# A change to a kernel

A Trainium2 kernel in raw Bass for eight cores. Each change is traced through the code before it is run; then its result is given, and at the end why.

## The inputs

From the reference program:

~~~python
D_MODEL = 1024
BATCH = 8
SEQ = 2048
DEPTH = 2
DEC_BATCH = 128
DEC_SEQ = 8
PAST_LEN = 16384
PAGE_SIZE = 128
MIX_WIDTH = D_MODEL
POOL_WIDTH = MIX_WIDTH // 2
CONV_WIDTH = MIX_WIDTH - POOL_WIDTH
POOL_WINDOWS = (2, 4, 8, 16)
N_POOL_GROUPS = len(POOL_WINDOWS)
POOL_GC = POOL_WIDTH // N_POOL_GROUPS
POOL_BUF = max(POOL_WINDOWS) - 1
CONV_K = 3
CONV_BUF = CONV_K - 1
N_CONV_HEADS = 8
D_FF = 4 * D_MODEL
PLE_DIM = 256
IN_COLS = POOL_WIDTH + 3 * CONV_WIDTH
EPS = 1e-6
kernel_name = "hybrid_pool_shortconv_decoder_step"
def setup_inputs(seed: int = 0) -> dict:
    key = jax.random.key(seed)
    ks = jax.random.split(key, 24)
    n = lambda k, s, sc=1.0: jax.random.normal(k, s, jnp.float32) * sc
    return {
        "x_prompt": n(ks[0], (BATCH, SEQ, D_MODEL)),
        "x_sample": n(ks[1], (DEC_BATCH, DEC_SEQ, D_MODEL)),
        "state_pool": n(ks[2], (DEPTH, DEC_BATCH, POOL_BUF, POOL_WIDTH)),
        "state_conv": n(ks[3], (DEPTH, DEC_BATCH, CONV_BUF, CONV_WIDTH)),
        "p_prompt": n(ks[4], (DEPTH, BATCH, SEQ, PLE_DIM)),
        "p_sample": n(ks[5], (DEPTH, DEC_BATCH, DEC_SEQ, PLE_DIM)),
        "norm_mix": 1.0 + n(ks[6], (DEPTH, D_MODEL), 0.05),
        "w_in": n(ks[7], (DEPTH, D_MODEL, IN_COLS), D_MODEL ** -0.5),
        "pool_w": n(ks[8], (DEPTH, N_POOL_GROUPS, POOL_GC, POOL_GC), POOL_GC ** -0.5),
        "pool_scale": 1.0 + n(ks[9], (DEPTH, POOL_WIDTH), 0.1),
        "conv_w": n(ks[10], (DEPTH, CONV_K, CONV_WIDTH), CONV_K ** -0.5),
        "conv_b": n(ks[11], (DEPTH, CONV_WIDTH), 0.02),
        "w_out": n(ks[12], (DEPTH, MIX_WIDTH, D_MODEL), MIX_WIDTH ** -0.5),
        "norm_mlp": 1.0 + n(ks[13], (DEPTH, D_MODEL), 0.05),
        "w_up": n(ks[14], (DEPTH, D_MODEL, D_FF), D_MODEL ** -0.5),
        "w_down": n(ks[15], (DEPTH, D_FF, D_MODEL), D_FF ** -0.5),
        "norm_ple": 1.0 + n(ks[16], (DEPTH, D_MODEL), 0.05),
        "w_ple_gate": n(ks[17], (DEPTH, D_MODEL, D_MODEL), D_MODEL ** -0.5),
        "w_ple_proj": n(ks[18], (DEPTH, PLE_DIM, D_MODEL), PLE_DIM ** -0.5),
        "norm_f": 1.0 + n(ks[19], (D_MODEL,), 0.05),
    }
~~~

## The kernel

This version passes the check below. Parts that the changes do not touch are left out, as marked.

~~~python
import numpy as np
from contextlib import ExitStack
import concourse.bass as bass
import concourse.mybir as mybir
from concourse.bass_utils import run_bass_kernel_spmd
F32 = mybir.dt.float32
BF16 = mybir.dt.bfloat16
AF = mybir.ActivationFunctionType
ALU = mybir.AluOpType
NCORES = 8
D = 1024
KT = 8
SEQ = 2048
NS = 128
NSEQ = 16
DSEQ = 8
DEPTH = 2
# ... lines 18 to 20 left out
POOL_BUF = 15
# ... lines 22 to 25 left out
TW = [512, 512, 512, 512, 128]
TOFF = [0, 512, 1024, 1536, 2048]
NTOK = SEQ + NS
NT = 5
SMP = 4
NSLOT = 9
# ... lines 32 to 38 left out
def by_tile():
    return [(c, t) for grp in ([0, SMP], [1], [2], [3]) for c in range(KT) for t in grp]
# ... lines 41 to 52 stand in the diff
    for c in range(4):
        woven += [(c, 1), (2 * c, SMP), (2 * c + 1, SMP)]
    return alone(0) + woven + alone(1)[4:] + alone(2) + alone(3)
def arrival():
    order = []
# ... lines 58 to 69 left out
    return shared(nm) and k in ((1, 3, 5) if nm[2] == 2 else (1, 4, 6))
def weight_blocks():
    out = []
    for l in range(DEPTH):
        for half in range(2):
# ... lines 75 to 81 stand in the diff
BLOCK_NO = {b: i for i, b in enumerate(BLOCKS)}
def block_of(key):
    kind, l = key[0], key[1]
    if kind == "in":
        part, g = key[2], key[3]
# ... lines 87 to 92 stand in the diff
def gathers(nm):
    return nm[2] != SMP and nm[:2] != ("mix", 0) and nm != ("fin", DEPTH - 1, 3)
# ... lines 95 to 97 left out
    return nm in (("mix", 1, SMP), ("fin", DEPTH - 1, SMP))
class Plan:
    def __init__(self):
        self.now, self.later, self.n = 0.0, [], 0
        self.bank, self.prior, self.held = {}, {}, set()
        self.next_bank, self.occupant = 0, [None] * 8
        self.steps = {}
        self.at = None
        self.slot, self.loads, self.slot_user, self.free = {}, {}, [None] * NSLOT, [True] * NSLOT
        self.before_load = {}
        self.issued, self.limit = 4, 4
        self.sums, self.rooted, self.waiting = {}, {}, {}
        self.lay_out()
    def take_bank(self, key, hold=False):
        while self.next_bank in self.held:
            self.next_bank = (self.next_bank + 1) % 8
        b = self.next_bank
        self.next_bank = (b + 1) % 8
        self.bank[key], self.prior[key], self.occupant[b] = b, self.occupant[b], key
        if hold:
            self.held.add(b)
        if key[0] in ("in", "out", "up", "down", "gate", "ple"):
            self.slot_user[self.slot[block_of(key)]] = key
        return b
    def more(self, limit=None):
        if limit is not None:
            self.limit = limit
        while self.issued < min(self.limit, len(BLOCKS)) and any(self.free):
            s = self.free.index(True)
# ... lines 127 to 133 stand in the diff
            self.free[self.slot[blk]] = True
            self.more()
    def put(self, *step):
        self.steps.setdefault(self.at, []).append(step)
# ... lines 138 to 156 left out
    def unit(self, key, t, n=KT):
        self.at = key
        self.advance(n * (TW[t] / 2400.0 + 0.0025))
    def follow(self, nm, k, wait, lag, pace, gap=1.5, then=None, head=None, slow=0.0):
        t = nm[2]
        gathered = gathers(nm)
        def square():
            self.put("sq", nm, k)
            if bunched(nm):
                if k == KT - 1:
                    self.after(lag, lambda: stat(None))
            elif reduced(nm):
                if k == KT - 1:
                    self.after(0.3, reduce)
            elif gathered:
                self.after(0.3, add)
            else:
                self.after(lag, lambda: stat(k))
        def add():
            self.put("add", nm, k)
            if k == KT - 1:
                self.after(8.7 + slow, lambda: stat(None))
# ... lines 179 to 215 left out
        self.after(wait, square)
    def lay_out(self):
        for i in range(4):
# ... lines 219 to 236 stand in the diff
    def first_half(self):
        def take(key, b):
            self.bank[key], self.prior[key], self.occupant[b] = b, self.occupant[b], key
# ... lines 240 to 257 left out
        self.at = ("first", "lead", 1)
# ... lines 259 to 263 left out
        self.at = ("first", "end", 1)
# ... lines 265 to 272 left out
        self.next_bank = 3
        self.at = ("in", 0, "b", 1, 3)
# ... lines 275 to 278 left out
        for half in in_halves(l):
# ... lines 280 to 291 left out
    def folds(self, l):
        def one(i):
            for gp in range(2):
                self.take_bank(("fold", l, i, gp))
# ... lines 296 to 318 stand in the diff
            joined = ("fin" if last else "mix", l if last else l + 1, 1) if t == SMP else None
            nm = ("fin", l, t) if last else ("mix", l + 1, t)
            self.take_bank(("gate", l, c, t))
            self.take_bank(("ple", l, c, t))
            if last:
                later = t == 3 and on_pool(c, t)
                pace = {SMP: 0.5, 1: 1.1, 2: 1.3, 3: 0.6}.get(t, 2.0)
                self.follow(nm, c, 4.4 if later else 3.0, 3.5 if t == 3 else 4.5, pace, gap=1.0 if t == 3 else 1.5, then="store", head=joined)
            else:
                pace = 0.9 if t == SMP else 2.4 if t == 3 else 2.0
                self.follow(nm, c, 3.0, 4.5, pace, gap=10.0 if t == 3 else 1.5, head=joined,
                            slow=3.0 if t == 3 else 0.0)
            self.unit(("gate", l, c, t), t, 10)
            if c % 2 and t == 3:
                self.done_with(("gate", l, c // 2))
                if c == KT - 1:
                    self.done_with(("ple", l, 0))
PLAN = Plan()
def norm_column(nm):
    return {"mix": V_NMIX + nm[1] * 8, "mlp": V_NMLP + nm[1] * 8, "ple": V_NPLE + nm[1] * 8, "fin": V_NF}[nm[0]]
class Signal:
    def __init__(self, nc, es, name, known, by=1):
        self.sem, self.name, self.by, self.n = es.enter_context(nc.semaphore(name)), name, by, 0
        self.known, self.seen = None if known is None else known[name], {}
    def up(self, key=None):
        self.n += self.by
        self.seen[key] = self.n
        return self.by
    def at(self, key):
        return 1 if self.known is None else self.known[key]
def program(known):
    nc = bass.Bass("TRN2", target_bir_lowering=False)
    dt_in = lambda name, shape: nc.dram_tensor(name, shape, F32, kind="ExternalInput").ap()
# ... lines 352 to 354 left out
    sp_in = dt_in("sp_in", [DEPTH, 128, 4, NSEQ * POOL_BUF])
    sc_in = dt_in("sc_in", [128, DEPTH, 4, NSEQ * CONV_BUF])
    p_in = dt_in("p_in", [DEPTH, 128, 2, NTOK])
# ... lines 358 to 371 left out
    plan = PLAN
    bank, steps, loads = plan.bank, plan.steps, plan.loads
    es = ExitStack()
    with es:
        sb = lambda name, shape, dt: es.enter_context(nc.sbuf_tensor(name, shape, dt))
        h = [sb(f"h{t}", [128, KT, TW[t]], F32) for t in range(NT)]
        xn = [sb(f"xn{t}", [128, KT, TW[t]], BF16) for t in range(NT)]
        fm_all = sb("fm", [128, KT * NTOK], BF16)
        fm = [fm_all[:, KT * TOFF[t]:KT * (TOFF[t] + TW[t])].rearrange("p (k n) -> p k n", k=KT) for t in range(NT)]
        ring = sb("ring", [128, NSLOT, KT * 256], BF16)
        pE = sb("pE", [128, 2176], F32)
        pT = pE[:].bitcast(BF16).rearrange("p (k n) -> p k n", k=2)
        sqf = sb("sqf", [128, 3, 512], F32)
        sqa = sb("sqa", [128, 2, 512], BF16)
        EH = sb("EH", [128, 4, NSEQ * POOL_BUF], F32)
# ... lines 387 to 397 left out
        arena = sb("arena", [128, 2600], F32)
        ps = [es.enter_context(nc.psum_tensor(f"ps{i}", [128, 512], F32)) for i in range(8)]
        af = lambda off, n: arena[:, off:off + n]
        E_T = [pE[:, i * 528:(i + 1) * 528] for i in range(4)]
# ... lines 402 to 408 stand in the diff
        stage = fm_all[:, KT * TOFF[3] + 6 * 512:KT * TOFF[3] + 8 * 512].bitcast(F32)
        first_sq = [sqf[:, i, :].bitcast(BF16)[:, j * 512:j * 512 + 512] for j in range(2) for i in range(3)]
        first_sq += [fm[t][:, k, :] for t in (2, 3) for k in (2, 3)]
        made = []
        def signal(name, by=1):
# ... lines 414 to 422 stand in the diff
        vec_in, cvh_in, eh_load, pw_in, p_load = [signal(n, 16) for n in ("vec_in", "cvh_in", "eh_load", "pw_in", "p_load")]
        st_npp, st_ncp, st_nps, st_ncs = [signal(n, 16) for n in ("st_npp", "st_ncp", "st_nps", "st_ncs")]
        st_y = [signal(f"st_y{i}", 16) for i in range(4)]
        vcol = lambda c: vec[:, c:c + 1]
        stored_before = {SMP: 0, 2: SMP, 3: 1}
        root_copy = {2: Z_T, 3: EH[:].rearrange("p a b -> p (a b)")[:, 0:512]}
# ... lines 429 to 434 stand in the diff
            name, l, t = nm
# ... lines 436 to 442 stand in the diff
            kind = key[0]
            if kind == "in":
                _, l, part, g, t = key
                if part == "u":
                    return cE, (l, g, t)
                if part == "c":
                    return cCV, (l, g, t)
# ... lines 450 to 457 stand in the diff
                _, l, c, t = key
                return (prod, (l, c, t)) if on_pool(c, t) else (hres, ("gate", l, c, t))
            if kind == "fold":
# ... lines 461 to 464 left out
        def square_place(nm, k):
            odd = gathered.index(nm) % 2
            if k == 0:
                return 2 if odd else 0
            return ((1, 0) if odd else (1, 2))[(k - 1) % 2]
# ... lines 470 to 474 left out
        u_turns, c_turns = [], []
# ... lines 476 to 488 left out
        u_before = lambda x: u_turns[u_at[x] - 4] if u_at[x] >= 4 else None
        c_before = lambda x: c_turns[c_at[x] - 2] if c_at[x] >= 2 else None
        c_last = lambda x: c_turns[c_at[x] - 1] if c_at[x] >= 1 else None
# ... lines 492 to 499 stand in the diff
        p_turns = {u: i for i, u in enumerate(p_keys)}
        last_in = lambda l: (l, 3, 3)
        def tensor_program(e):
            def bank_free(key):
                prior = plan.prior[key]
                if prior is not None and prior[0] != "warm":
                    s, at = read_by(prior)
                    e.wait_ge(s.sem, s.at(at))
            def weights_in(key, cc):
                blk = block_of(key)
                s = slot_in[plan.slot[blk]]
                e.wait_ge(s.sem, s.at(blk))
                if cc and BLOCK_NO[blk] < 4:
                    e.wait_ge(late_in[BLOCK_NO[blk]].sem, late_in[BLOCK_NO[blk]].at(blk))
            def product(key, cc, act, t, ready=None, n=KT):
                b, tw, blk = bank[key], TW[t], block_of(key)
                bank_free(key)
                for k in range(n):
                    if ready:
                        ready(k)
                    mm = e.matmul(ps[b][:, 0:tw], lhsT=wcol(blk, cc, k), rhs=act[t][:, k, :], start=k == 0, stop=k == n - 1)
                mm.then_inc(full.sem, full.up(key))
# ... lines 522 to 590 left out
            def lead(t, order):
                for i, k in order:
                    key = ("in", 0, PARTS[i], 0, t)
                    if k == 0:
                        bank_free(key)
                        if t == 0:
                            weights_in(key, 0)
                    if i == 0:
                        e.wait_ge(xnd.sem, xnd.at((("mix", 0, t), k)))
# ... lines 600 to 605 stand in the diff
                first_sums(("mix", 0, 0), k, k + 2)
                warm(1 + k // 2, (8, 8, 8, 30)[k // 2])
# ... lines 608 to 628 left out
            for l in range(DEPTH):
# ... lines 630 to 638 left out
                for c, t in by_tile():
                    key = ("out", l, c, t)
                    if t == 0:
                        e.wait_ge(fold.sem, fold.at(("fold", l, c // 2, 1)))
                    def mixed(k, t=t, c=c):
                        if c == 0:
                            if k < 4:
                                e.wait_ge(win.sem, win.at((l, k, t)))
                            else:
                                e.wait_ge(tap.sem, tap.at(("y", l, k - 4, t)))
                    product(key, c % 2, fm, t, mixed)
                    behind(key)
                for q in range(4):
                    for c, t in up_order(q):
                        key = ("up", l, q, c, t)
                        if t == 0 and c % 2 == 0:
# ... lines 655 to 668 stand in the diff
                    if t in (0, SMP) and c % 2 == 0:
                        weights_in(key, 0)
                    product(key, c % 2, xn, t, normed(("ple", l, t)) if c == 0 else None)
                    bank_free(key2)
                    if (c, t) == (0, 0):
                        weights_in(key2, 0)
                        e.wait_ge(p_load.sem, p_load.at(l))
                    for kk in range(2):
                        mm = e.matmul(ps[bank[key2]][:, 0:TW[t]], lhsT=ring[:, plan.slot[("ple", l, 0)], kk * D + c * 128:kk * D + c * 128 + 128],
# ... lines 678 to 681 left out
        def scalar_program(e):
            def take_root(nms):
                for nm in nms:
                    b, tw = bank[("stat", nm)], TW[nm[2]]
                    e.wait_ge(full.sem, full.at(("stat", nm, KT - 1 if nm[:2] == ("mix", 0) else None)))
                    e.activation(out=ps[b][:, 0:tw], in_=ps[b][:, 0:tw], func=AF.Ln, scale=1.0 / D, bias=EPS).then_inc(root.sem, root.up(("ln", nm)))
                for nm in nms:
                    b, tw = bank[("stat", nm)], TW[nm[2]]
                    e.wait_ge(root.sem, root.at(("ln", nm)))
                    if shared(nm):
                        if nm[2] == 3:
                            e.wait_ge(st_nps.sem, st_nps.at(DEPTH - 1))
                        e.activation(out=root_copy[nm[2]], in_=ps[b][:, 0:tw], func=AF.Exp, scale=-0.5).then_inc(root.sem, root.up(("copy", nm)))
                        e.wait_ge(root.sem, root.at(("copy", nm)))
                    e.activation(out=ps[b][:, 0:tw], in_=ps[b][:, 0:tw], func=AF.Exp, scale=-0.5).then_inc(root.sem, root.up(nm))
            def behind(key):
# ... lines 698 to 704 stand in the diff
                            e.activation(out=sqs[:, k, :], in_=h[t][:, k, :], func=AF.Square).then_inc(sq.sem, sq.up((nm, k)))
                            continue
                        if not gathers(nm):
                            if k == 0:
                                e.wait_ge(full.sem, full.at(("gate", DEPTH - 1, KT - 1, 0)))
                            e.activation(out=xn[0][:, k, :], in_=h[t][:, k, :], func=AF.Square).then_inc(sq.sem, sq.up((nm, k)))
                            continue
# ... lines 712 to 718 stand in the diff
                        nm, k = step[1], step[2]
                        y = yt[nm[2] % 2][:, k, :]
                        e.wait_ge(rooted.sem, rooted.at((nm, k)))
                        e.activation(out=y, in_=y, func=AF.Identity, scale=vcol(norm_column(nm) + k)).then_inc(scaled.sem, scaled.up((nm, k)))
                    elif step[0] == "fold":
                        _, l, i, gp = step
                        e.wait_ge(full.sem, full.at(step))
                        e.activation(out=ring[:, plan.slot[("out", l, i)], gp * 512:gp * 512 + 512], in_=ps[bank[step]][:], func=AF.Copy).then_inc(fold.sem, fold.up(step))
# ... lines 727 to 739 left out
            def copy_u(x):
                l, g, t = x
                b, tw = bank[("in", l, "u", g, t)], TW[t]
# ... lines 743 to 820 left out
            for l in range(DEPTH):
# ... lines 822 to 831 left out
                                behind(("in", l, "v", g, t))
                                behind(("in", l, "b", g, t))
# ... lines 834 to 860 stand in the diff
                        e.activation(out=root_copy[3][:, 0:1], in_=invcnt[:, 0:1], func=AF.Ln).then_inc(root.sem, root.up("tables"))
                    behind(key)
            behind("end")
        def vector_program(e):
            def apply(nm, k):
                name, l, t = nm
                b, tw = bank[("stat", nm)], TW[t]
# ... lines 868 to 878 left out
            def behind(key):
                for step in steps.get(key, ()):
                    if step[0] == "apply" and not applied_on_pool(step[1], step[2]):
                        apply(step[1], step[2])
                    elif step[0] == "sum":
                        nm = step[1]
                        e.wait_ge(sq.sem, sq.at((nm, KT - 2)))
                        e.tensor_reduce(out=ssum7, in_=sqs[:, 0:KT - 1, :].rearrange("p k n -> p n k"), axis=mybir.AxisListType.X, op=ALU.add).then_inc(summed.sem, summed.up())
                        e.wait_ge(sq.sem, sq.at((nm, KT - 1)))
                        e.wait_ge(summed.sem, summed.n)
                        e.tensor_tensor(out=ssum[:], in0=ssum7, in1=sqs[:, KT - 1, :], op=ALU.add).then_inc(summed.sem, summed.up(nm))
# ... lines 890 to 962 left out
            def scale_pool_w(l, src):
                e.wait_ge(pw_in.sem, pw_in.at(l))
                for g in range(4):
                    e.tensor_scalar(out=pwb[:, g, :], in0=src[:, g * 128:(g + 1) * 128], scalar1=vcol(V_PSC + l * 4 + g), scalar2=0.5 if g == 0 else 1.0,
                                    op0=ALU.mult, op1=ALU.mult).then_inc(pws.sem, pws.up(l))
# ... lines 968 to 1009 left out
            for l in range(DEPTH):
# ... lines 1011 to 1022 left out
                def residual(key, c, t):
# ... lines 1024 to 1042 stand in the diff
                    G = G_T[g_turns[key] % 2][:, 0:tw]
                    e.wait_ge(sig.sem, sig.at(key))
                    e.wait_ge(full.sem, full.at(("ple", l, c, t)))
                    if on_pool(c, t):
                        i = p_turns[key]
                        if i >= 2:
                            e.wait_ge(hpool.sem, hpool.at(p_keys[i - 2][1:]))
                        e.tensor_tensor(out=TMP_T[i % 2][:, 0:tw], in0=G, in1=ps[b2][:, 0:tw], op=ALU.mult).then_inc(prod.sem, prod.up((l, c, t)))
# ... lines 1051 to 1056 left out
        def gpsimd_program(e):
            def load(blk):
                kind, l, i = blk
                s = plan.slot[blk]
                user = plan.before_load[blk]
# ... lines 1062 to 1069 left out
            def behind(key):
                for step in steps.get(key, ()):
                    if step[0] == "add" and step[2]:
                        nm, k = step[1], step[2]
                        n = gathered.index(nm)
                        acc = sqf[:, square_place(nm, 0), :]
                        e.wait_ge(sq.sem, sq.at((nm, k)))
                        if k > 1:
                            e.wait_ge(add.sem, add.at((nm, k - 1)))
                        out = acc
                        if k == KT - 1:
                            out = sqa[:, n % 2, :]
                            if n >= 2:
                                e.wait_ge(full.sem, full.at(("stat", gathered[n - 2], None)))
                        e.tensor_tensor(out=out, in0=acc, in1=sqf[:, square_place(nm, k), :], op=ALU.add).then_inc(add.sem, add.up((nm, k)))
                    elif step[0] == "apply" and applied_on_pool(step[1], step[2]):
                        nm, k = step[1], step[2]
                        t = nm[2]
                        s = st_y[2 * (t % 2) + k // 4]
# ... lines 1089 to 1096 stand in the diff
                if was:
                    e.wait_ge(win.sem, win.at(was))
                if l == 1 and u_at[x] - u_at[(1, 0, 0)] < 4:
                    e.wait_ge(full.sem, full.at(("ple", 0, 7, 3)))
                if t == SMP:
                    if g == 0:
                        e.wait_ge(eh_load.sem, eh_load.at(l))
# ... lines 1104 to 1163 left out
            for cc in range(2):
                for i in range(4):
                    o = slice(cc * KT * 128, (cc + 1) * KT * 128)
                    _, l, n = BLOCKS[i]
# ... lines 1168 to 1177 left out
            for l in range(DEPTH):
                for half in in_halves(l):
                    for grp in in_groups(l):
                        for g in (2 * half, 2 * half + 1):
# ... lines 1182 to 1184 left out
                            for t in grp:
# ... lines 1186 to 1189 left out
                                    keep_sum((l, g, t))
                                behind(("in", l, "v", g, t))
# ... lines 1192 to 1207 stand in the diff
                        e.wait_ge(prod.sem, prod.at((l, c, t)))
                        e.tensor_tensor(out=h[t][:, c, :], in0=h[t][:, c, :], in1=TMP_T[p_turns[key] % 2][:, 0:TW[t]], op=ALU.add).then_inc(hpool.sem, hpool.up((l, c, t)))
                    behind(key)
            behind("end")
        def sync_program(e):
# ... lines 1213 to 1229 left out
            def behind(key):
                for step in steps.get(key, ()):
                    if step[0] == "store":
                        store_y(step[1])
# ... lines 1234 to 1243 left out
            for l in range(DEPTH):
                for g in range(4):
                    e.wait_ge(kE.sem, kE.at((l, g, 3)))
                e.dma_start(out=npp[l], in_=carryE[:, :, 1:POOL_BUF + 1]).then_inc(st_npp.sem, st_npp.up(l))
                e.wait_ge(kCV.sem, kCV.at((l, 3, 3)))
                e.dma_start(out=ncp[l], in_=carryCV[:]).then_inc(st_ncp.sem, st_ncp.up(l))
                e.wait_ge(eh_out.sem, eh_out.at((l, 3, SMP)))
# ... lines 1251 to 1260 stand in the diff
            for s in [st_npp, st_ncp, st_nps, st_ncs] + st_y:
                e.wait_ge(s.sem, s.n)
        block = es.enter_context(nc.Block())
        @block.tensor
        def _(e):
            tensor_program(e)
        @block.scalar
        def _(e):
            scalar_program(e)
        @block.vector
        def _(e):
            vector_program(e)
        @block.gpsimd
        def _(e):
            gpsimd_program(e)
        @block.sync
        def _(e):
            sync_program(e)
    return nc, {s.name: s.seen for s in made}
def build():
    _, counts = program(None)
# ... lines 1282 to 1318 left out
    R = res.results
# ... lines 1320 to 1328 left out
~~~

## The check

Each version is built for the chip and then run in the instruction-level simulator with its race detector on. The run must end, and the outputs must be finite and agree with the reference within bounds. A version can fail by a data race, a semaphore race, a deadlock, NaN or inf, wrong values, a read of memory that it has not written, or a refusal by the build. The simulator fills memory that was never written with NaN and refuses most reads of bytes that still belong to an earlier tile.

## Change 1, to the kernel above

~~~diff
--- before.py
+++ after.py
@@ -41,12 +41,38 @@
 def by_column():
     return [(c, t) for c in range(KT) for t in range(NT)]
 def up_order(q):
+    rest = [(c, t) for j in range(0 if q else 2, 4) for t in (0, 1, SMP, 2, 3) for c in (2 * j, 2 * j + 1)]
     if q:
-        return by_column()
-    return [(c, t) for wave in ([0, SMP, 1], [2], [3]) for c in range(4) for t in wave] + \
-           [(c, t) for c in range(4, KT) for t in range(NT)]
-def down_order(q):
-    return by_tile() if q == 3 else by_column()
+        return rest
+    return [(c, t) for wave in ([0, SMP, 1], [2], [3]) for c in range(4) for t in wave] + rest
+PAIRS = ((0, 1), (2, 3))
+PRODUCTS = (1, 5, 6, 2, 7, 3, 4)
+CHAIN = {1: "a", 6: "a", 7: "a", 4: "a", 5: "b", 3: "b", 2: "e"}
+ADDED_TO = {1: (0, 0), 2: (0, 0), 6: (0, 1), 3: (0, 1), 4: (1, 0), 5: (1, 1), 7: (1, 1)}
+COMPLETES = {2: (0, 0), 3: (0, 1), 4: (1, 0), 7: (1, 1)}
+SUM_OF = {5: 1, 6: 2, 7: 3, 3: 4}
+def down_keys(l, q):
+    out = []
+    for pr in range(2):
+        for two in ((0, 1), (2, 3)):
+            out += [("prod", l, q, pr, mp, i) for i in PRODUCTS for mp in two]
+        if pr == 0:
+            out += [("down", l, q, c, SMP) for c in range(KT)]
+    return out
+def completed(key):
+    if key[0] == "down":
+        return key[3], key[4]
+    _, l, q, pr, mp, i = key
+    if i not in COMPLETES:
+        return None
+    dm, dt = COMPLETES[i]
+    return 2 * mp + dm, PAIRS[pr][dt]
+def completing(l, q):
+    return {completed(key): key for key in down_keys(l, q) if completed(key)}
+def feature(nm, k):
+    if nm[0] != "ple" or nm[2] == SMP:
+        return k
+    return [c for c, t in (completed(key) for key in down_keys(nm[1], 3) if completed(key)) if t == nm[2]][k]
 def gate_order(l):
     alone = lambda t: [(c, t) for c in range(KT)]
     woven = []
@@ -75,7 +101,9 @@
             out += [("in", l, part * 2 + half) for part in (0, 2, 3, 1)]
         out += [("out", l, i) for i in range(4)]
         for q in range(4):
-            out += [("up", l, q * 4 + i) for i in range(4)] + [("down", l, q * 4 + i) for i in range(4)]
+            out += [("up", l, q * 4 + i) for i in range(4)]
+            out += [("sum", l, j) for j in range(1, 5)] if q == 0 else []
+            out += [("down", l, q * 4 + i) for i in range(4)]
         out += [("ple", l, 0)] + [("gate", l, i) for i in range(4)]
     return out
 BLOCKS = weight_blocks()
@@ -87,6 +115,8 @@
         return ("in", l, {"u": 0, "b": 1, "c": 2, "v": 3}[part] * 2 + g // 2)
     if kind in ("up", "down"):
         return (kind, l, key[2] * 4 + key[3] // 2)
+    if kind == "prod":
+        return ("down", l, key[2] * 4 + key[4])
     if kind == "ple":
         return ("ple", l, 0)
     return (kind, l, key[2] // 2)
@@ -127,7 +157,8 @@
             blk = BLOCKS[self.issued]
             self.slot[blk], self.free[s] = s, False
             self.before_load[blk] = self.slot_user[s]
-            self.loads.setdefault(self.at, []).append(blk)
+            if blk[0] != "sum":
+                self.loads.setdefault(self.at, []).append(blk)
             self.issued += 1
     def done_with(self, *blks):
         for blk in blks:
@@ -219,18 +250,10 @@
             self.slot[BLOCKS[i]], self.free[i] = i, False
         for l in range(DEPTH):
             self.in_stage(l)
-            self.res_stage("out", l, None, by_tile(), "mlp", 0.6)
+            self.out_stage(l)
             for q in range(4):
                 self.up_stage(l, q)
-                if q == 3:
-                    self.res_stage("down", l, q, down_order(q), "ple", 1.7)
-                else:
-                    for c, t in down_order(q):
-                        key = ("down", l, q, c, t)
-                        self.take_bank(key)
-                        self.unit(key, t)
-                        if t == SMP and c % 2:
-                            self.done_with(block_of(key))
+                self.down_stage(l, q)
             self.gate_stage(l)
         self.at = "end"
         self.drain()
@@ -296,23 +319,48 @@
                 self.put("fold", l, i, gp)
         for i in range(4):
             self.after(2.0 + 2.5 * i, lambda i=i: one(i))
-    def res_stage(self, kind, l, q, order, norm, pace3):
-        for c, t in order:
-            key = (kind, l, c, t) if q is None else (kind, l, q, c, t)
+    def out_stage(self, l):
+        for c, t in by_tile():
+            key = ("out", l, c, t)
             self.take_bank(key)
-            self.follow((norm, l, t), c, 0.0, 5.0, pace3 if t == 3 else 1.0)
+            self.follow(("mlp", l, t), c, 0.0, 5.0, 0.6 if t == 3 else 1.0)
             self.unit(key, t)
             if t == 3 and c % 2:
                 self.done_with(block_of(key))
     def up_stage(self, l, q):
-        for c, t in up_order(q):
+        for i, (c, t) in enumerate(up_order(q)):
             key = ("up", l, q, c, t)
             self.take_bank(key)
             self.unit(key, t)
             if q == 0 and (c, t) == (3, 3):
                 self.done_with(("up", l, 0), ("up", l, 1))
-            elif t == SMP and c % 2 and (q or c > 3):
+            elif t == 3 and c % 2 and (q or c > 3):
                 self.done_with(block_of(key))
+            if i >= len(up_order(q)) - 20 and i % 5 == 4:
+                self.put("sums", l, q, 3 - (len(up_order(q)) - 1 - i) // 5)
+    def down_stage(self, l, q):
+        done = {t: 0 for t in range(NT)}
+        for key in down_keys(l, q):
+            small = key[0] == "down"
+            if small:
+                self.take_bank(key)
+            else:
+                _, _, _, pr, mp, i = key
+                if i in (1, 5, 2):
+                    self.take_bank(("chain", l, q, pr, mp, CHAIN[i]))
+                self.slot_user[self.slot[block_of(key)]] = key
+                if i in SUM_OF:
+                    self.slot_user[self.slot[("sum", l, SUM_OF[i])]] = key
+            self.at = key
+            if q == 3 and completed(key):
+                c, t = completed(key)
+                self.follow(("ple", l, t), done[t], 0.0, 5.0, 1.7 if t == 3 else 1.0)
+                done[t] += 1
+            self.unit(key, SMP if small else 0, KT if small else 4)
+            if not small and pr == 1 and i == 4:
+                self.done_with(block_of(key))
+                if q == 3 and mp == 3:
+                    self.done_with(*[("sum", l, j) for j in range(1, 5)])
     def gate_stage(self, l):
         last = l == DEPTH - 1
         for c, t in gate_order(l):
@@ -402,7 +450,11 @@
         T_T = [af(0, 528), af(528, 528)]
         CV_T = [af(1056, 516), af(1572, 516)]
         Z_T = af(2088, 512)
-        R_T = [af(0, 512), af(512, 512), af(1024, 512), af(1536, 512)]
+        in_pE, in_arena = pE[:].bitcast(BF16), arena[:].bitcast(BF16)
+        in_EH = EH[:].rearrange("p a b -> p (a b)").bitcast(BF16)
+        TOK1 = [in_pE[:, 0:2048], in_arena[:, 0:2048]]
+        TOK2 = [in_pE[:, 2048:4096], in_arena[:, 2048:4096]]
+        TOK4 = [in_arena[:, 4096:5120], in_EH[:, 0:1024]]
         G_T = [af(0, 512), af(512, 512)]
         TMP_T = [af(1024, 512), af(1536, 512)]
         yt = [fm_all[:, i * 8192:(i + 1) * 8192].bitcast(F32).rearrange("p (k n) -> p k n", k=KT) for i in range(2)]
@@ -414,9 +466,9 @@
             made.append(Signal(nc, es, name, known, by))
             return made[-1]
         full = signal("full")
-        sq, root, cE, cCV, zf, relu, sig, fold, scaled = [signal(n) for n in ("sq", "root", "cE", "cCV", "zf", "relu", "sig", "fold", "scaled")]
-        sqv, xnd, cvp, win, tap, hres, fsq, prod, pws, summed = [signal(n) for n in ("sqv", "xnd", "cvp", "win", "tap", "hres", "fsq", "prod", "pws", "summed")]
-        const, add, eh_in, eh_out, kE, kS, kCV, cvh, hpool, rooted = [signal(n) for n in ("const", "add", "eh_in", "eh_out", "kE", "kS", "kCV", "cvh", "hpool", "rooted")]
+        sq, root, cE, cCV, zf, relu, fsq, sig, fold, scaled = [signal(n) for n in ("sq", "root", "cE", "cCV", "zf", "relu", "fsq", "sig", "fold", "scaled")]
+        sqv, xnd, cvp, win, tap, hres, tsum, prod, pws, summed = [signal(n) for n in ("sqv", "xnd", "cvp", "win", "tap", "hres", "tsum", "prod", "pws", "summed")]
+        const, add, eh_in, eh_out, kE, kS, kCV, cvh, hpool, rooted, wsum = [signal(n) for n in ("const", "add", "eh_in", "eh_out", "kE", "kS", "kCV", "cvh", "hpool", "rooted", "wsum")]
         slot_in = [signal(f"slot{i}", 16) for i in range(NSLOT)]
         late_in = [signal(f"late{i}", 16) for i in range(4)]
         x_in = [[signal(f"x{t}_{i}", 16) for i in range(n)] for t, n in enumerate((4, 4, 2, 2, 1))]
@@ -429,6 +481,16 @@
         def wcol(blk, cc, k):
             o = (cc * KT + k) * 128 if blk[0] == "in" else k * 256 + cc * 128
             return ring[:, plan.slot[blk], o:o + 128]
+        def weight_part(blk, cc, half):
+            return ring[:, plan.slot[blk], :].rearrange("p (k c n) -> p k c n", k=KT, c=2)[:, 4 * half:4 * half + 4, cc, :]
+        def weight_sum(l, j, mp):
+            return ring[:, plan.slot[("sum", l, j)], mp * 512:mp * 512 + 512]
+        def token_sum(j, pr, k, n=1):
+            if j == 3:
+                return fm[PAIRS[pr][1]][:, k:k + n, :].rearrange("p k n -> p (k n)")
+            if j == 4:
+                return TOK4[k // 2][:, k % 2 * 512:k % 2 * 512 + n * 512]
+            return (TOK1 if j == 1 else TOK2)[pr][:, k * 512:k * 512 + n * 512]
         def x_part(t, k):
             return x_in[t][k * len(x_in[t]) // KT]
         def norm_input(nm, k):
@@ -436,7 +498,7 @@
             if name == "mlp":
                 return hres, ("out", l, k, t)
             if name == "ple":
-                return hres, ("down", l, 3, k, t)
+                return hres, completing(l, 3)[feature(nm, k), t]
             lg = l if name == "fin" else l - 1
             return (hpool, (lg, k, t)) if on_pool(k, t) else (hres, ("gate", lg, k, t))
         def read_by(key):
@@ -450,8 +512,10 @@
                 return (cvp, (l, g, t)) if part == "v" else (tap, ("y", l, g, t))
             if kind in ("out", "down"):
                 return hres, key
+            if kind == "chain":
+                return hres, ("prod",) + key[1:5] + ({"a": 4, "b": 3, "e": 2}[key[5]],)
             if kind == "up":
-                return relu, key
+                return fsq, key
             if kind == "gate":
                 return sig, key
             if kind == "ple":
@@ -492,8 +556,6 @@
         e_tok = lambda T: T[:, 0:NSEQ * ER].rearrange("p (s r) -> p s r", r=ER)
         cv_tok = lambda T: T[:, 0:NSEQ * CR].rearrange("p (s r) -> p s r", r=CR)
         rows = lambda T: T.rearrange("p (s r) -> p s r", r=DSEQ)
-        up_turns = {u: i for i, u in enumerate([("up", l, q, c, t) for l in range(DEPTH) for q in range(4) for c, t in up_order(q)])}
-        up_keys = list(up_turns)
         g_keys = [("gate", l, c, t) for l in range(DEPTH) for c, t in gate_order(l)]
         g_turns = {u: i for i, u in enumerate(g_keys)}
         p_keys = [u for u in g_keys if on_pool(u[2], u[3])]
@@ -600,6 +662,41 @@
                     mm = e.matmul(ps[bank[key]][:, 0:512], lhsT=wcol(block_of(key), 0, k), rhs=xn[t][:, k, :], start=k == 0, stop=k == KT - 1)
                     if k == KT - 1:
                         mm.then_inc(full.sem, full.up(key))
+            def share(key):
+                _, l, q, pr, mp, i = key
+                lo, hi = PAIRS[pr]
+                blk, b = block_of(key), bank[("chain", l, q, pr, mp, CHAIN[i])]
+                first = i in (1, 5, 2)
+                if first:
+                    bank_free(("chain", l, q, pr, mp, CHAIN[i]))
+                else:
+                    before = ("prod", l, q, pr, mp, {6: 1, 7: 6, 4: 7, 3: 5}[i])
+                    e.wait_ge(hres.sem, hres.at(before))
+                if pr == 0:
+                    if i == 1:
+                        weights_in(key, 0)
+                    if i in SUM_OF:
+                        e.wait_ge(wsum.sem, wsum.at((l, q, mp, SUM_OF[i])))
+                if mp == 0:
+                    if i in (1, 2):
+                        e.wait_ge(fsq.sem, fsq.at(("up", l, q, 3 if i == 1 else 7, lo)))
+                    elif i == 3:
+                        e.wait_ge(fsq.sem, fsq.at(("up", l, q, 7, hi)))
+                    else:
+                        e.wait_ge(tsum.sem, tsum.at((l, q, pr, {5: 1, 6: 2, 7: 3, 4: 4}[i], 1)))
+                for k in range(4):
+                    if i in SUM_OF:
+                        w = weight_sum(l, SUM_OF[i], mp)[:, k * 128:k * 128 + 128]
+                    else:
+                        w = weight_part(blk, 1 if i == 4 else 0, 0 if i == 1 else 1)[:, k, :]
+                    if i == 1:
+                        act = fm[lo][:, k, :]
+                    elif i in (2, 3):
+                        act = fm[lo if i == 2 else hi][:, 4 + k, :]
+                    else:
+                        act = token_sum({5: 1, 6: 2, 7: 3, 4: 4}[i], pr, k)
+                    mm = e.matmul(ps[b][:], lhsT=w, rhs=act, start=first and k == 0, stop=k == 3, skip_group_check=True)
+                mm.then_inc(full.sem, full.up(key))
             e.wait_ge(const.sem, const.at("ones"))
             warm(0, 56)
             for k in range(0, KT, 2):
@@ -655,14 +752,14 @@
                             weights_in(key, 0)
                         product(key, c % 2, xn, t, normed(("mlp", l, t)) if q == 0 and c == 0 else None)
                         behind(key)
-                    for c, t in down_order(q):
-                        key = ("down", l, q, c, t)
-                        if t == 0 and c % 2 == 0:
-                            weights_in(key, 0)
-                        def squared(k, t=t, c=c):
+                    for key in down_keys(l, q):
+                        if key[0] == "prod":
+                            share(key)
+                        else:
+                            c = key[3]
                             if c == 0:
-                                e.wait_ge(fsq.sem, fsq.at(("up", l, q, k, t)))
-                        product(key, c % 2, fm, t, squared)
+                                e.wait_ge(fsq.sem, fsq.at(("up", l, q, KT - 1, SMP)))
+                            product(key, c % 2, fm, SMP)
                         behind(key)
                 for c, t in gate_order(l):
                     key, key2 = ("gate", l, c, t), ("ple", l, c, t)
@@ -698,7 +795,7 @@
                 for step in steps.get(key, ()):
                     if step[0] == "sq":
                         nm, k = step[1], step[2]
-                        t = nm[2]
+                        t, c = nm[2], feature(nm, k)
                         s, at = norm_input(nm, k)
                         e.wait_ge(s.sem, s.at(at))
                         if t == SMP:
@@ -712,7 +809,7 @@
                         freed = square_freed(nm, k)
                         if freed:
                             e.wait_ge(add.sem, add.at(freed))
-                        e.activation(out=sqf[:, square_place(nm, k), :], in_=h[t][:, k, :], func=AF.Square).then_inc(sq.sem, sq.up((nm, k)))
+                        e.activation(out=sqf[:, square_place(nm, k), :], in_=h[t][:, c, :], func=AF.Square).then_inc(sq.sem, sq.up((nm, k)))
                     elif step[0] == "root":
                         take_root(plan.rooted[step[1]])
                     elif step[0] == "scale":
@@ -834,27 +931,25 @@
                 for c, t in by_tile():
                     behind(("out", l, c, t))
                 for q in range(4):
-                    for c, t in up_order(q):
-                        key = ("up", l, q, c, t)
-                        b, tw, i = bank[key], TW[t], up_turns[key]
-                        e.wait_ge(full.sem, full.at(key))
-                        if q == 0 and i % (4 * 40) == 0:
-                            e.wait_ge(tap.sem, tap.at(("y",) + last_in(l)))
-                            e.wait_ge(kCV.sem, kCV.at(last_in(l)))
-                        if i >= 4:
-                            e.wait_ge(fsq.sem, fsq.at(up_keys[i - 4]))
-                        e.activation(out=R_T[i % 4][:, 0:tw], in_=ps[b][:, 0:tw], func=AF.Relu).then_inc(relu.sem, relu.up(key))
+                    order = [("up", l, q, c, t) for c, t in up_order(q)]
+                    for key, ahead in zip([None] + order, order + [None]):
+                        if ahead:
+                            e.wait_ge(full.sem, full.at(ahead))
+                            x = ps[bank[ahead]][:, 0:TW[ahead[4]]]
+                            e.activation(out=x, in_=x, func=AF.Relu).then_inc(relu.sem, relu.up(ahead))
+                        if key:
+                            _, _, _, c, t = key
+                            e.wait_ge(relu.sem, relu.at(key))
+                            e.activation(out=fm[t][:, c, :], in_=ps[bank[key]][:, 0:TW[t]], func=AF.Square).then_inc(fsq.sem, fsq.up(key))
+                            behind(key)
+                    for key in down_keys(l, q):
                         behind(key)
-                    for c, t in down_order(q):
-                        behind(("down", l, q, c, t))
                 for c, t in gate_order(l):
                     key = ("gate", l, c, t)
                     b, tw, i = bank[key], TW[t], g_turns[key]
                     e.wait_ge(full.sem, full.at(key))
                     if i >= 2:
                         e.wait_ge(prod.sem, prod.at(g_keys[i - 2][1:]))
-                    if (c, t) == (0, 0):
-                        e.wait_ge(fsq.sem, fsq.at(("up", l, 3, 7, SMP)))
                     e.activation(out=G_T[i % 2][:, 0:tw], in_=ps[b][:, 0:tw], func=AF.Sigmoid).then_inc(sig.sem, sig.up(key))
                     if key == g_keys[-1]:
                         e.wait_ge(st_nps.sem, st_nps.at(DEPTH - 1))
@@ -1024,19 +1119,55 @@
                     e.wait_ge(full.sem, full.at(key))
                     e.tensor_tensor(out=h[t][:, c, :], in0=h[t][:, c, :], in1=ps[bank[key]][:, 0:TW[t]], op=ALU.add).then_inc(hres.sem, hres.up(key))
                     behind(key)
+                def token_sums(q, pr, j, js):
+                    lo, hi = PAIRS[pr]
+                    k = 2 * (j % 2)
+                    block = lambda t, half: fm[t][:, 4 * half + k:4 * half + k + 2, :].rearrange("p k n -> p (k n)")
+                    T = lambda i: token_sum(i, pr, k, 2)
+                    for i in js:
+                        if i == 1:
+                            if pr == 0 and q == 0 and k == 0:
+                                e.wait_ge(kE.sem, kE.at((l, 3, 3)))
+                                e.wait_ge(eh_out.sem, eh_out.at((l, 3, SMP)))
+                                e.wait_ge(kCV.sem, kCV.at(last_in(l)))
+                                e.wait_ge(kS.sem, kS.at((l, 3, 2)))
+                            e.wait_ge(fsq.sem, fsq.at(("up", l, q, k + 1, hi)))
+                            a, b, op = block(hi, 0), block(lo, 0), ALU.subtract
+                        elif i == 3:
+                            e.wait_ge(fsq.sem, fsq.at(("up", l, q, 4 + k + 1, hi)))
+                            a, b, op = block(hi, 1), block(hi, 0), ALU.subtract
+                        elif i == 2:
+                            e.wait_ge(tsum.sem, tsum.at((l, q, pr, 1, k // 2)))
+                            a, b, op = block(hi, 1), T(1), ALU.subtract
+                        else:
+                            if pr == 0 and q == 0 and k == 2:
+                                e.wait_ge(st_nps.sem, st_nps.at(l))
+                            e.wait_ge(tsum.sem, tsum.at((l, q, pr, 2, k // 2)))
+                            a, b, op = block(lo, 1), T(2), ALU.subtract
+                        e.tensor_tensor(out=T(i), in0=a, in1=b, op=op).then_inc(tsum.sem, tsum.up((l, q, pr, i, k // 2)))
                 for c, t in by_tile():
                     residual(("out", l, c, t), c, t)
                 for q in range(4):
                     for c, t in up_order(q):
-                        key = ("up", l, q, c, t)
-                        R = R_T[up_turns[key] % 4][:, 0:TW[t]]
-                        e.wait_ge(relu.sem, relu.at(key))
-                        e.tensor_tensor(out=fm[t][:, c, :], in0=R, in1=R, op=ALU.mult).then_inc(fsq.sem, fsq.up(key))
+                        behind(("up", l, q, c, t))
+                        if q == 0 and l + 1 < DEPTH and (c, t) == (0, 0):
+                            scale_pool_w(l + 1, Z_T)
+                        if c % 2 and t in (1, 3):
+                            pr, j = t // 2, c // 2
+                            token_sums(q, pr, j, (1,) if j < 2 else (3, 2, 4) if pr == 0 else (3, 2))
+                    for key in down_keys(l, q):
+                        if key[0] == "down":
+                            residual(key, key[3], SMP)
+                            continue
+                        _, _, _, pr, mp, i = key
+                        dm, dt = ADDED_TO[i]
+                        x = h[PAIRS[pr][dt]][:, 2 * mp + dm, :]
+                        e.wait_ge(full.sem, full.at(key))
+                        e.tensor_tensor(out=x, in0=x, in1=ps[bank[("chain", l, q, pr, mp, CHAIN[i])]][:], op=ALU.add).then_inc(hres.sem, hres.up(key))
                         behind(key)
-                    if q == 2 and l + 1 < DEPTH:
-                        scale_pool_w(l + 1, Z_T)
-                    for c, t in down_order(q):
-                        residual(("down", l, q, c, t), c, t)
+                        if (pr, mp, i) == (0, 3, 4):
+                            for j in range(2):
+                                token_sums(q, 1, j, (4,))
                 for c, t in gate_order(l):
                     key = ("gate", l, c, t)
                     tw, b2 = TW[t], bank[("ple", l, c, t)]
@@ -1089,8 +1220,26 @@
                         e.wait_ge(root.sem, root.at(("copy", nm)))
                         e.wait_ge(s.sem, s.at(stored_before[t]))
                         e.tensor_tensor(out=yt[t % 2][:, k, :], in0=h[t][:, k, :], in1=root_copy[t], op=ALU.mult).then_inc(rooted.sem, rooted.up((nm, k)))
+                    elif step[0] == "sums":
+                        weight_sums(*step[1:])
                 for blk in loads.get(key, ()):
                     load(blk)
+            def weight_sums(l, q, mp):
+                blk = ("down", l, 4 * q + mp)
+                s = slot_in[plan.slot[blk]]
+                e.wait_ge(s.sem, s.at(blk))
+                square = lambda j: weight_sum(l, j, mp).rearrange("p (k n) -> p k n", k=4)
+                a11, a12, a21, a22 = [weight_part(blk, cc, half) for cc in range(2) for half in range(2)]
+                for j, a, b, op in ((1, a21, a22, ALU.add), (2, square(1), a11, ALU.subtract), (3, a11, a21, ALU.subtract), (4, a12, square(2), ALU.subtract)):
+                    if q == 0:
+                        user = plan.before_load[("sum", l, j)]
+                        e.wait_ge(full.sem, full.at(user))
+                    else:
+                        i = {1: 5, 2: 6, 3: 7, 4: 3}[j]
+                        e.wait_ge(full.sem, full.at(("prod", l, q - 1, 1, mp, i)))
+                    if j in (2, 4):
+                        e.wait_ge(wsum.sem, wsum.at((l, q, mp, j // 2)))
+                    e.tensor_tensor(out=square(j), in0=a, in1=b, op=op).then_inc(wsum.sem, wsum.up((l, q, mp, j)))
             def head_u(x):
                 l, g, t = x
                 was = u_before(x)
@@ -1192,16 +1341,14 @@
                                 behind(("in", l, "b", g, t))
                 for c, t in by_tile():
                     behind(("out", l, c, t))
-                for x in u_turns:
-                    if x[0] == l and x[1] == 3:
-                        e.wait_ge(win.sem, win.at(x))
-                e.wait_ge(cE.sem, cE.at(last_in(l)))
-                e.dma_start(out=pT, in_=p_in[l]).then_inc(p_load.sem, p_load.up(l))
                 for q in range(4):
                     for c, t in up_order(q):
                         behind(("up", l, q, c, t))
-                    for c, t in down_order(q):
-                        behind(("down", l, q, c, t))
+                    for key in down_keys(l, q):
+                        behind(key)
+                        if key == ("prod", l, 3, 0, 3, 4):
+                            e.wait_ge(full.sem, full.at(key))
+                            e.dma_start(out=pT, in_=p_in[l]).then_inc(p_load.sem, p_load.up(l))
                 for c, t in gate_order(l):
                     key = ("gate", l, c, t)
                     if on_pool(c, t):
@@ -1251,10 +1398,10 @@
                 e.dma_start(out=nps[l], in_=EH[:]).then_inc(st_nps.sem, st_nps.up(l))
                 e.dma_start(out=ncs[l], in_=CVH[:, l]).then_inc(st_ncs.sem, st_ncs.up(l))
                 if l + 1 < DEPTH:
-                    e.wait_ge(st_nps.sem, st_nps.at(l))
-                    e.dma_start(out=EH[:], in_=sp_in[l + 1]).then_inc(eh_load.sem, eh_load.up(l + 1))
                     e.wait_ge(tap.sem, tap.at(("y",) + last_in(l)))
                     e.dma_start(out=Z_T, in_=pool_w[l + 1].rearrange("p a b -> p (a b)")).then_inc(pw_in.sem, pw_in.up(l + 1))
+                    e.wait_ge(full.sem, full.at(("prod", l, 3, 1, 3, 4)))
+                    e.dma_start(out=EH[:], in_=sp_in[l + 1]).then_inc(eh_load.sem, eh_load.up(l + 1))
             for c, t in gate_order(DEPTH - 1):
                 behind(("gate", DEPTH - 1, c, t))
             behind("end")
~~~

### Trace

1. Hunks in order.
- Order helpers: `up_order` by pairs of columns; `PRODUCTS`, `CHAIN`, `ADDED_TO`, `COMPLETES`, `SUM_OF`, `down_keys`, `feature`.
- Weight blocks: four `("sum", l, j)` blocks per layer take ring slots without loads; `prod` maps to a `down` block.
- Plan: `out_stage`, a new `down_stage` with three chain banks per `mp`, `sums` steps.
- Buffers: `R_T` goes; `TOK1`, `TOK2`, `TOK4` alias `pE`, `arena`, `EH`.
- Semaphores: `fsq` moves to ScalarE; `tsum` and `wsum` are new.
- TensorE: `share`. ScalarE: relu in PSUM, then square into `fm`. VectorE: `token_sums` and partial adds. Pool: `weight_sums`, with `p_in` later. Sync: `EH` reload later.

2. Algebra. Is the seven-product form right? S1=A21+A22, S2=S1−A11, S3=A11−A21, S4=A12−S2. T1=B12−B11, T2=B22−T1, T3=B22−B12, and sum 4 is B21−T2. Chain a holds P1, P1+P6, P1+P6+P7, and then adds A22·(B21−T2). Chain b holds P5, then P5+P3; chain e holds P2.
- (0,0) gets P1+P2.
- (0,1) gets P1+P6+P5+P3.
- (1,1) gets P5+P1+P6+P7.
- (1,0) gets the last state of a.
All four are correct, and `COMPLETES` names the later add of each.

3. Accumulation. Product 6 uses `start=False` after VectorE read the bank. `e.wait_ge(hres.sem, hres.at(before))` orders the read before the write. By the Trainium skill's PSUM page the bits survive that read, so product 6 adds, provided no other group starts in the bank. That proviso goes to step 8.

4. Up stage. ScalarE writes relu back to the fp32 bank, waits `relu.at(key)`, and squares into `fm[t]`. Both operands are legal. `read_by` of an up bank is now `fsq`, so bank reuse follows the square. Next-quarter writes to `fm` wait `full` of an up key, which TensorE issues after the shares; those waited on `tsum`. T3 overwrites `fm[hi]` half 0; its only other reader is T1, and product 7 waits `tsum` of T3.

5. Scratch aliases. `TOK1[0]` and `TOK2[0]` fill 4096 of 4352 bf16 in `pE`; `p_in` lands there after `full` of `("prod", l, 3, 0, 3, 4)`, the last pair-0 use. `TOK4[0]` covers arena floats 2048 to 2560, over `Z_T` (2088 to 2600). Does it destroy the next `pool_w`? `scale_pool_w` now runs at up (0,0) of q 0, earlier on VectorE. `TOK4[1]` is 1024 of 1920 bf16 in `EH`, gated by `st_nps.at(l)`; the reload waits the last share. Pair 1 rewrites `TOK4` only after VectorE has waited `full` of the last pair-0 product 4.

6. Ring slots. Nine slots: four sums, four up blocks, and `down` 0. In q 0, step i=19 frees two (down 1 and 2), and i=29 frees one (down 3). The sums run at i=24, 29, 34, 39 for mp 0 to 3, so each `down` load has been issued on Pool first. For q>0, frees at i=9, 19, 29 give the same cover. Sum overwrites wait for the last pair-1 product that read them.

7. Pool arithmetic: `weight_sums` touches SBUF bf16 only, with a wait on `wsum` between dependent sums. Legal.

8. Bank rotation. `take_bank` hands out eight banks in turn, skipping only held ones, and the chain takes do not hold. One group takes a0, a1 (units 0, 1), b0, b1 (2, 3), e0, e1 (6, 7): six banks. a0 is busy until unit 12, product 4 of the first `mp`. Can three other takes come in between? In q<3 nothing follows, and six fit. In q==3, `follow` is called for the `ple` norms, and each needs `bank[("stat", nm)]`.

9. Times for q 3. A unit is 4·(512/2400+0.0025)=0.863 µs, a group of 14 is 12.08 µs. Count from the start of pair 0's second group.
- Tile 1 completes its last feature at product 3, mp 3, unit 11, start 9.5. Square at 0.0, add at 0.3, then `self.after(8.7 + slow, ...)`: stat at about 18.5.
- Tile 0 completes at unit 13, start 11.2: stat at about 20.2.
- The eight sample keys take 64·0.0558=3.57 µs, so pair 1 starts at 15.65.
- The sample stat: the last key starts at 15.2, and lag 5.0 gives about 20.2. If the sample norm is instead summed per feature, its first stat is at about 17.1.
All three stats come after a0 (15.65) and before e1 (15.65+7·0.863=21.7).

10. Banks then: let a0 be at rotation position x. The takes are a0, a1, b0, b1, the three stats and e0, eight in all whatever their interleaving; e1 is the ninth and returns to x. Banks held across the span would only make the return sooner. Can two norms share a bank? `take_root` uses `ps[b][:, 0:tw]` from column 0, and tiles 0 and 1 fill 512 columns each, so no sharing. The body of `stat` is left out; that it takes one bank per norm rests on this indexing.

11. Consequence. `prior[e1]` is `("chain", l, 3, 1, 0, "a")`. `read_by` gives `hres` at `("prod", l, 3, 1, 0, 4)`. At product 2 of mp 1 TensorE executes `bank_free(("chain", ...))` and waits for that count. VectorE raises it only after `full` of product 4 mp 0, which TensorE issues five units later. The queue cannot get past its own wait. If a stat slips behind e1, the ninth take is that stat, still ahead of unit 12, and its own bank wait would close the same cycle; without a wait it would clear chain a's bits.

12. Remaining place: the square order. `feature` maps the k-th completed column, and the ScalarE square reads `h[t][:, c, :]` after `hres` of that completing key; in the gathered path a sum over all eight columns does not depend on order. Nothing fails there.

13. Weighing. Algebra, aliases and slots hold. The rotation in q 3, pair 1, gives a second chain the bank of an unfinished one, with a wait pointing forward in TensorE's own program; this follows from the plan's fixed timetable, already in layer 0, not from a schedule. The left-out stat body is the uncertainty. The forecast is a hang.

Verdict before the run: it deadlocks (chance of passing: 35 in 100).

### Result

The version deadlocked.

~~~text
DeadlockException: Deadlock detected!
simulate(): machine quiescent with 5 timeline(s) still parked — deadlock:
  Core 0: PL waits for ACT, ACT waits for PL.
  Core 0: PL is stuck at I-16373 (EventSemaphore, just before kernel.py:1215): sq (Sem101) is 69 and must be >= 71. ACT I-11072 (Activation, kernel.py:812) would add 1, but comes 1 instruction after I-11071, where ACT is stuck; 197 more instructions would add to it.
  Core 0: ACT is stuck at I-11071 (EventSemaphore, just before kernel.py:812): add (Sem122) is 29 and must be >= 41. PL I-16374 (TensorTensor, kernel.py:1215) would add 1, but comes 1 instruction after I-16373, where PL is stuck; 131 more instructions would add to it.
  Core 0: PE is stuck at I-4389 (EventSemaphore, just before kernel.py:596): add (Sem122) is 29 and must be >= 40. PL I-16374 (TensorTensor, kernel.py:1215) would add 1, but comes 1 instruction after I-16373, where PL is stuck; 131 more instructions would add to it.
  Core 0: DVE is stuck at I-14035 (EventSemaphore, just before kernel.py:981): sq (Sem101) is 69 and must be >= 90. ACT I-11072 (Activation, kernel.py:812) would add 1, but comes 1 instruction after I-11071, where ACT is stuck; 197 more instructions would add to it.
  Core 0: SP is stuck at I-17425 (EventSemaphore, just before kernel.py:1404): full (Sem100) is 570 and must be >= 597. PE I-4390 (Matmult, kernel.py:596) would add 1, but comes 1 instruction after I-4389, where PE is stuck; 773 more instructions would add to it.
~~~

## Trying a fix

Lines 812 and 1215 are ACT's gathered square and Pool's gathered add. Four `mlp` norms give 28 adds, so 29 is tile 0's `ple` k=1. Counting `down_keys` onwards makes 41 tile 0's k=6, 40 (PE's wait) tile 1's k=7. ACT is at tile 1's k=0, whose `square_place` is 2, likely freed by tile 0's k=6; that square stands later on ACT. Pool needs 71, tile 1's k=1. The interleaved `follow` calls in `down_stage` set this off; two gathered norms cannot overlap in `sqf`. Each pair's second tile must be squared after its first, as `gathered` orders them. Steps 10 and 11 name another cycle, not reached: chains a and b stay open while stats advance the rotation, so those banks need holding.

~~~diff
--- before.py
+++ after.py
@@ -348,5 +348,5 @@
                 _, _, _, pr, mp, i = key
                 if i in (1, 5, 2):
-                    self.take_bank(("chain", l, q, pr, mp, CHAIN[i]))
+                    self.take_bank(("chain", l, q, pr, mp, CHAIN[i]), hold=i != 2)
                 self.slot_user[self.slot[block_of(key)]] = key
                 if i in SUM_OF:
@@ -355,7 +355,13 @@
             if q == 3 and completed(key):
                 c, t = completed(key)
-                self.follow(("ple", l, t), done[t], 0.0, 5.0, 1.7 if t == 3 else 1.0)
-                done[t] += 1
+                if t not in (1, 3):
+                    self.follow(("ple", l, t), done[t], 0.0, 5.0, 1.0)
+                    done[t] += 1
+                if t in (0, 2) and done[t] == KT:
+                    for k in range(KT):
+                        self.follow(("ple", l, t + 1), k, 0.4 * (k + 1), 5.0, 1.7 if t == 2 else 1.0)
             self.unit(key, SMP if small else 0, KT if small else 4)
+            if not small and i in (3, 4):
+                self.held.discard(self.bank[("chain", l, q, pr, mp, CHAIN[i])])
             if not small and pr == 1 and i == 4:
                 self.done_with(block_of(key))
~~~

Tile 1's and tile 3's squares now follow the first tile's last, 0.4 apart, ending at 3.2, before the gate stage's first square at about 3.9, so `sqf` is handed over in order. Four held chain banks and three stats leave one bank, which e0 and e1 can share. The risks are left-out code in `follow` that counts on other timing, a fourth held bank, and faults in layer 1 that the run never reached. Passing is somewhat likelier than not. Chance of passing: 62 in 100.

The patched version passed the check.

The pass confirms that ordering the squares removes the wait cycle; it was not run on a chip. "cannot overlap in `sqf`" is too strict: tile 1's k=0 may follow tile 0's add 6 before add 7. `square_freed` and the holding of stat banks were guesses at left-out lines. The chain holds, untested alone, guard against steps 10 and 11's cycle, not a reported one. All squares of tiles 1 and 3 now stand after the last square of their pair's first tile.

## Why change 1 failed

The slots of `sqf` are made for one gathered norm after another: the next norm's first square takes the slot that the previous one uses for k=2, 4 and 6, and its second square takes the slot of k=7. The rule, from `square_place` and the wait on `add.at(freed)`, is that on ScalarE the first square of a gathered norm must stand after the previous norm's square 6, and its second square after the previous norm's square 7. The body of `square_freed` is left out, but the 41 in the message is the count of tile 0's add 6. Before the change `by_tile()` kept it, since each full tile finished its eight columns before the next full tile began.

A chip would hang too (not run): the Trainium skill's page on hangs lists unsatisfiable semaphore waits as a cause.

The trace in hindsight. The forecast was right, but by a wrong cause: the reported cycle is between ACT and Pool over `sqf`, not in TensorE's bank rotation.

Step 12 is false: "Nothing fails there". It checked that the sum does not depend on order, but not which slot each square takes or when that slot is free.

Step 13 is wrong in naming the bank as what hangs the run. In steps 8 to 11 the count holds if three stats fall between (a0 to e1 is then nine takes), but it rests on the left-out stat body, and the failing run did not reach that point. The patched version holds the banks of chains a and b, and no run tried the ordered squares without those holds, so this cycle is neither confirmed nor excluded.

Step 9's two times for the sample stat are unsupported: DVE is parked before the `tensor_reduce` of a `sum` step, so the sample norm takes the `reduced` path, whose delay is left out.

To carry over. When a change reorders work so that two tiles' reductions interleave, replay the shared scratch rotation slot by slot with both engines' semaphore counts, since a rotation made for one norm after another can wait on an add later in the other engine's program.
